# A change to a kernel

A Trainium2 kernel in raw Bass. Each change is traced through the code before it is run; then its result is given, and at the end why.

## The inputs

From the reference program:

~~~python
D_MODEL = 1024
BATCH = 1
SEQ = 128
DEPTH = 2
DEC_BATCH = 1
DEC_SEQ = 512
PAST_LEN = 128
GRID_W = 64
HEAD_DIM = 64
GQA_HEADS = 8
GQA_KV_HEADS = 2
GQA_GROUP = GQA_HEADS // GQA_KV_HEADS
GLA_HEADS = 4
GLA_DK = 64
GLA_DV = 128
GLA_RANK = 16
GLA_TAU = 16.0
GLA_CHUNK = 64
DIFF_HEADS = 4
DIFF_DV = 2 * HEAD_DIM
N_BRANCH = 3
BRANCH_W = 512
FFN_HIDDEN = ((8 * D_MODEL + 3 * 256 - 1) // (3 * 256)) * 256
ROPE_THETA = 10000.0
Q_BLOCK = 128
EPS = 1e-6
SPLIT_SIZES = (
    GQA_HEADS * HEAD_DIM, GQA_KV_HEADS * HEAD_DIM, GQA_KV_HEADS * HEAD_DIM,
    GLA_HEADS * GLA_DK, GLA_HEADS * GLA_DK, GLA_HEADS * GLA_DV, 2 * GLA_RANK, GLA_HEADS * GLA_DV,
    DIFF_HEADS * 2 * HEAD_DIM, DIFF_HEADS * 2 * HEAD_DIM, DIFF_HEADS * DIFF_DV,
    N_BRANCH * D_MODEL,
)
N_IN = sum(SPLIT_SIZES)
kernel_name = 'hybrid_diffusion_gqa_gla_diffattn_step'
~~~

The reference program's inputs, by name, type and shape:

~~~text
x_prompt: float32 [1, 128, 1024]
x_sample: float32 [1, 512, 1024]
c: float32 [1, 1024]
cache_gqa_k: float32 [1, 2, 128, 2, 64]
cache_gqa_v: float32 [1, 2, 128, 2, 64]
state_gla: float32 [1, 2, 2, 4, 64, 128]
cache_diff_k: float32 [1, 2, 128, 4, 2, 64]
cache_diff_v: float32 [1, 2, 128, 4, 128]
c_ctx: float32 [1024]
w_mod: float32 [2, 1024, 6144]
b_mod: float32 [2, 6144]
norm1: float32 [2, 1024]
norm2: float32 [2, 1024]
w_in: float32 [2, 1024, 6944]
gqa_q_norm: float32 [2, 64]
gqa_k_norm: float32 [2, 64]
gla_alpha_up: float32 [2, 2, 16, 256]
gla_alpha_bias: float32 [2, 2, 256]
gla_out_norm: float32 [2, 128]
diff_q_norm: float32 [2, 64]
diff_k_norm: float32 [2, 64]
diff_lambda: float32 [2, 4, 64]
diff_sub_norm: float32 [2, 128]
w_branch: float32 [2, 3, 512, 1024]
w_out: float32 [2, 1024, 1024]
w_ffn_in: float32 [2, 1024, 5632]
w_ffn_out: float32 [2, 2816, 1024]
~~~

## The kernel

This version passes the check below. Parts that the changes do not touch are left out, as marked.

~~~python
import math
from contextlib import ExitStack, contextmanager
import numpy as np
import concourse.bass as bass
from concourse import mybir
F32 = mybir.dt.float32
F32R = mybir.dt.float32r
I32 = mybir.dt.int32
ACT = mybir.ActivationFunctionType
ALU = mybir.AluOpType
AX = mybir.AxisListType
ds = bass.ds
P = 128
D = 1024
KT = D // P
# ... lines 16 to 19 left out
HALF = 320
TILE_AT = [0, 128, 384, 512, 256]
POS = [0, 1, 3, 4, 2]
T = 2 * HALF
# ... lines 24 to 46 left out
        self.sem, self.base, self.local = sem, 0, 0
# ... lines 48 to 80 left out
        self.hH = at("hH", [P, KT, T], 20480, F32R)
        self.hL = at("hL", [P, KT, T], 40960, F32R)
# ... lines 83 to 169 left out
        self.n_x0 = at("n_x0", [P, 4, T], x0 + 10240)
        self.n_x1 = at("n_x1", [P, 4, T], x0 + 30720)
# ... lines 172 to 176 left out
        self.t_high = at("t_high", [P, 3, 4, HALF], x1, F32R)
        self.t_low = at("t_low", [P, 3, 4, HALF], x1 + 15360, F32R)
        self.t_sum = at("t_sum", [P, 3, 4, HALF], x1 + 15360)
# ... lines 180 to 183 left out
    def sem(self, name):
        if name not in self.sems:
            self.sems[name] = self.ctx.enter_context(self.nc.semaphore(name))
        return self.sems[name]
# ... lines 188 to 198 left out
def high_part(nc, m, act, slot, loaded, used=None):
# ... lines 200 to 202 left out
    nc.scalar.activation(m.wH[:, slot, :], m.raw[:, slot, :], ACT.Copy).then_inc(m.sem("high_ready"), 1)
def low_part(nc, m, dve, s, slot):
    dve.wait_ge(m.sem("high_ready"), s + 1)
    nc.vector.tensor_tensor(m.wL[:, slot, :], m.raw[:, slot, :], m.wH[:, slot, :].bitcast(F32),
                            ALU.subtract).then_inc(m.sem("low_ready"), 1)
# ... lines 208 to 214 left out
def next_high(nc, m, act, nxt, *used):
# ... lines 216 to 218 left out
    nc.scalar.activation(m.wH[:, 0, 0:nxt[0]], m.raw[:, 0, 0:nxt[0]], ACT.Copy).then_inc(m.sem("next_high"), 1)
def next_low(engine, m, eng, nxt, to=None):
    eng.wait_ge(m.sem("next_high"), 1)
    engine.tensor_tensor((m.wL[:, 0, :] if to is None else to)[:, 0:nxt[0]], m.raw[:, 0, 0:nxt[0]], m.wH[:, 0, 0:nxt[0]].bitcast(F32),
                            ALU.subtract).then_inc(m.sem("next_low"), 1)
# ... lines 224 to 233 left out
def row_part(nc, m, wh, wl, tt, bank, cols, part):
    nk = SLAB // cols
    k0 = part * nk if nk < KT else 0
    for k in range(nk):
        for q, (a, w) in enumerate(((m.hL, wh), (m.hH, wl), (m.hH, wh))):
# ... lines 239 to 266 left out
def row_tile(nc, m, slot, tt, bank):
    wh = m.wH[:, slot, :].rearrange("p (k c) -> p k c", k=KT)
    wl = m.wL[:, slot, :].rearrange("p (k c) -> p k c", k=KT)
    for k in range(KT):
        for q, (a, w) in enumerate(((m.hL, wh), (m.hH, wl), (m.hH, wh))):
# ... lines 272 to 287 left out
def mod_rows(nc, m, b, bank):
    return nc.scalar.activation(m.mrow[:, b:b + 2, :], m.ps[:, bank:bank + 2, :], ACT.Copy)
# ... lines 290 to 368 left out
def gate_subtract(nc, m, pool, u):
    ke, b = unit_buffers(m, u)[2], m.g_t[u % 3]
    pool.wait_ge(m.sem("softplus"), u + 1)
    nc.gpsimd.tensor_tensor(ke, ke, b[:, :], ALU.subtract).then_inc(m.sem("la_done"), 1)
def gate_to_end(nc, m, pool, u):
# ... lines 374 to 377 left out
    nc.gpsimd.tensor_tensor(ke.rearrange("p (c t) -> p c t", t=CH), cum[:, :, last].broadcast_to([P, NCH, CH]), cum,
                            ALU.subtract).then_inc(m.sem("to_end"), 1)
# ... lines 380 to 391 left out
def gla(nc, m, d, L, nxt):
# ... lines 393 to 398 left out
    with m.block() as block:
# ... lines 400 to 438 left out
        def _(act):
            for u in range(4):
                act.wait_ge(m.sem("ke_turned"), u + 1)
                nc.scalar.activation(m.g_ker[:, u, :, :].rearrange("p t c -> p (t c)"),
                                     m.ps[:, 2 * u:2 * u + 2, :].rearrange("p b c -> p (b c)")[:, 0:T], ACT.Copy
                                     ).then_inc(m.sem("ke_rows"), 1)
            def rows(p):
# ... lines 446 to 448 left out
                nc.scalar.activation(m.gmrow[:, :], m.ps[:, 3, :], ACT.Copy).then_inc(m.sem("mod_rows"), 1)
# ... lines 450 to 480 left out
        def _(pe):
# ... lines 482 to 557 left out
            for a in range(2 * TT):
# ... lines 559 to 563 left out
                elif a == 2:
                    state_steps(3)
                if a in (1, 3, 6):
                    mod((1, 3, 6).index(a) + 1)
                elif a in (2, 4, 7):
                    turn((2, 4, 7).index(a) + 1)
        @block.vector
        def _(dve):
# ... lines 572 to 623 left out
            for a in range(2 * TT):
# ... lines 625 to 628 left out
                elif a == 2:
                    chain(2, range(5, 9))
                elif a == 3:
                    chain(3, range(0, 5))
                elif a == 4:
# ... lines 634 to 641 left out
                if a in (2, 4, 7):
                    add_mod((2, 4, 7).index(a) + 1)
# ... lines 644 to 649 left out
def project_attention(nc, m, d, L):
    WIDE = 512
    slabs = [(C_GQ, WIDE, 0), (C_GQ, WIDE, 1), (C_DQ, WIDE, 0), (C_DQ, WIDE, 1), (C_GK, W256, 1),
             (C_DK, WIDE, 0), (C_DK, WIDE, 1), (C_DV, WIDE, 0), (C_DV, WIDE, 1)]
# ... lines 654 to 666 left out
    def consumed(s):
        if slabs[s][2] == 0:
            return m.sem("half_done"), sum(part == 0 for _, _, part in slabs[:s + 1])
        return m.sem("tile_done"), 5 * group[s] + 5
# ... lines 671 to 673 left out
    with m.block() as block:
# ... lines 675 to 704 left out
        def _(act):
# ... lines 706 to 733 left out
            for s in range(n):
                if s + 1 < n:
                    high(s + 1)
                for tt in range(TT):
                    t = 5 * group[s] + tt
                    if slabs[s][2]:
                        act.wait_ge(m.sem("tile_done"), t + 1)
                        nc.scalar.activation(place(s)[:, :, tt, :],
                                             m.ps[:, t % 6, 0:slabs[s][1]].rearrange("p (b c) -> p b c", c=P),
                                             ACT.Copy).then_inc(m.sem("tile_copied"), 1)
                    if s == 4 and tt == 2:
                        squares(3)
                    for after, buf, b, tiles, stored, _ in turns.get(s, ()):
                        if after == tt:
# ... lines 748 to 750 left out
                            nc.scalar.activation(buf[:, b, 0:tiles, :].rearrange("p t c -> p (t c)"),
                                                 m.ps[:, 6:8, :].rearrange("p b c -> p (b c)")[:, 0:tiles * P], ACT.Copy,
# ... lines 753 to 812 left out
        def _(pe):
            turn = 0
            for s in range(n):
                pe.wait_ge(m.sem("low_ready"), s + 1)
                _, cols, part = slabs[s]
                for tt in range(TT):
# ... lines 819 to 824 left out
                    if part:
                        last.then_inc(m.sem("tile_done"), 1)
                    elif tt == TT - 1:
# ... lines 828 to 842 left out
def attention(nc, m, d, L, nxt):
# ... lines 844 to 900 left out
    with m.block() as block:
# ... lines 902 to 911 left out
        def _(pe):
# ... lines 913 to 942 left out
            def values(s, out):
# ... lines 944 to 954 left out
                elif kind == "diff":
# ... lines 956 to 958 left out
                elif kind == "ctx gqa":
# ... lines 960 to 1007 left out
        def _(act):
# ... lines 1009 to 1021 left out
            def copy(s, c):
                first, n, o, mod, by, _, _ = chunks[c]
                if mod is not None:
# ... lines 1025 to 1027 left out
                    nc.scalar.activation(m.mrow[:, mod % 8 // 2, (mod % 2) * W256:(mod % 2 + 1) * W256],
                                         bank(c)[:, 0:W256], ACT.Copy).then_inc(m.sem("chunk_copied_act"), 1)
                elif by == "act":
                    act.wait_ge(m.sem("chunk_done"), done_of(c))
                    ins = nc.scalar.activation(m.eT[:, s % 2, first:first + n, :].rearrange("p t c -> p (t c)"),
                                               bank(c)[:, 0:n * P], ACT.Copy)
                    if o is not None:
                        _, qt, j = steps[o]
                        ins = nc.scalar.activation(m.rq[:, j, POS[qt], :], bank(c)[:, n * P:(n + 1) * P], ACT.Copy)
# ... lines 1037 to 1155 left out
def merge(nc, m, d, L, nxt):
# ... lines 1157 to 1159 left out
    with m.block() as block:
# ... lines 1161 to 1175 left out
        def _(act):
# ... lines 1177 to 1180 left out
            def high(dp, s):
                slot = s % 2
                act.wait_ge(m.sem(f"slab_loaded{slot}"), dp * 48 + 16 * (s // 2 + 1))
                act.wait_ge(m.sem("tile_done"), dp * 12 + 2 * s + 2)
                n = SLAB if slot == 0 else 1024
                nc.scalar.activation(m.wH[:, slot, 0:n], m.raw[:, slot, 0:n], ACT.Copy).then_inc(m.sem("high_ready"), 1)
            for t in range(12):
                if t < 4:
                    nc.scalar.activation(m.oH[:, t, :], m.rq[:, t, :, :].rearrange("p t c -> p (t c)"), ACT.Copy
# ... lines 1190 to 1193 left out
                nc.scalar.activation(halves(m.oH[:, t, :]), m.ps[:, 2 * pair:2 * pair + 2, 0:HALF], ACT.Copy
# ... lines 1195 to 1197 left out
            def split(ks):
                for k in ks:
                    act.wait_ge(m.sem("mixed"), 4 * (k // 2 + 1))
                    nc.scalar.activation(m.hH[:, k, :], m.mix[:, k, :], ACT.Copy).then_inc(m.sem("mix_high"), 1)
            def round_(dp, first, last):
                for i in range(3):
                    if not (first and i == 0):
                        high(dp, 2 * i + 1)
                    for c in range(2):
                        act.wait_ge(m.sem("tile_done"), dp * 12 + 4 * i + c + 1 + 4)
# ... lines 1208 to 1210 left out
                    if last and i == 2:
                        act.wait_ge(m.sem("next_loaded0"), nxt[2])
                        act.wait_ge(m.sem("tile_done"), 12 * pairs + 2)
                        for b in range(4):
                            nc.scalar.activation(ring_block(m.ring_high, b, 4), block_raw(m, 0, nxt[0], b // 2, b % 2),
                                                 ACT.Copy).then_inc(m.sem("next_high"), 1)
# ... lines 1217 to 1225 left out
            for b in range(2):
                nc.scalar.activation(ring_block(m.ring_high, 4 + b, 4), block_raw(m, 1, nxt[0], 0, b), ACT.Copy
                                     ).then_inc(m.sem("next_high"), 1)
        @block.vector
        def _(dve):
# ... lines 1231 to 1236 left out
            def low(dp, s):
# ... lines 1238 to 1240 left out
                nc.vector.tensor_tensor(m.wL[:, slot, 0:n], m.raw[:, slot, 0:n], m.wH[:, slot, 0:n].bitcast(F32),
                                        ALU.subtract).then_inc(m.sem("low_ready"), 1)
            for t in range(12):
# ... lines 1244 to 1246 left out
                if t < 4:
                    ins = nc.vector.tensor_tensor(m.oL[:, t, :], m.rq[:, t, :, :].rearrange("p t c -> p (t c)"), high,
                                                  ALU.subtract)
                else:
                    ins = nc.vector.tensor_tensor(halves(m.oL[:, t, :]), m.ps[:, 2 * pair:2 * pair + 2, 0:HALF],
                                                  halves(high), ALU.subtract)
# ... lines 1253 to 1259 left out
            def split(ks):
                for k in ks:
                    dve.wait_ge(m.sem("mix_high"), k + 1)
                    nc.vector.tensor_tensor(m.hL[:, k, :], m.mix[:, k, :], m.hH[:, k, :].bitcast(F32),
                                            ALU.subtract).then_inc(m.sem("mix_low"), 1)
            def round_(dp, first, last):
                for i in range(3):
                    if not (first and i == 0):
                        low(dp, 2 * i + 1)
                    if last and i == 2:
                        for b in range(4):
                            dve.wait_ge(m.sem("next_high"), b + 1)
                            nc.vector.tensor_tensor(ring_block(m.ring_low, b, 4), block_raw(m, 0, nxt[0], b // 2, b % 2),
                                                    ring_block(m.ring_high, b, 4).bitcast(F32), ALU.subtract
# ... lines 1274 to 1277 left out
                    for c in range(2):
                        dve.wait_ge(m.sem("tile_done"), dp * 12 + 4 * i + 2 + c + 1 + 4)
# ... lines 1280 to 1293 left out
            for b in range(2):
                dve.wait_ge(m.sem("next_high"), 5 + b)
                nc.vector.tensor_tensor(ring_block(m.ring_low, 4 + b, 4), block_raw(m, 1, nxt[0], 0, b),
                                        ring_block(m.ring_high, 4 + b, 4).bitcast(F32), ALU.subtract
# ... lines 1298 to 1300 left out
        def _(pe):
            pe.sem_inc(m.sem("tile_done"), 4)
            steps = [(c, k) for c in range(2) for k in range(KT)]
            for t in range(4, 12):
# ... lines 1305 to 1318 left out
                for c, k in steps[2 * t - 8:2 * t - 6]:
                    last = transposed_tile(nc, m, 0, c * P, W256, KT, m.hH, m.hL, 0, c, [k])
                    if k == KT - 1:
                        last.then_inc(m.sem("tile_done"), 1)
            pe.wait_ge(m.sem("turned_low"), 12)
            def round_(dp, first):
                for i in range(3):
                    if not (first and i == 0):
                        pe.wait_ge(m.sem("low_ready"), dp * 6 + 2 * i + 3)
                        for c in range(2):
                            pe.wait_ge(m.sem("gates_ready"), dp * 6 + 2 * i + c + 1)
                            transposed_tile(nc, m, 0, c * P, W256, KT, m.hH, m.hL, 0, c).then_inc(m.sem("tile_done"), 1)
                    pe.wait_ge(m.sem("low_ready"), dp * 6 + 2 * i + 4)
                    for c in range(2):
                        pe.wait_ge(m.sem("gated"), dp * 6 + 2 * i + c + 1)
                        transposed_tile(nc, m, 1, c * P, W256, 4, m.oH, m.oL, 4 * i, 2 + c).then_inc(m.sem("tile_done"), 1)
# ... lines 1335 to 1339 left out
            for k in range(KT):
                pe.wait_ge(m.sem("mix_low"), k + 1)
                for c in range(2):
                    w, kk = 2 * c + k // 4, k % 4
                    wh, wl = ring_block(m.ring_high, w, 4), ring_block(m.ring_low, w, 4)
                    for q, (x, a) in enumerate(((wl, m.hH), (wh, m.hL), (wh, m.hH))):
# ... lines 1346 to 1366 left out
OUT, IN, SEVEN, BACK, COLS, ROWS = "w_out", "w_ffn_in", "w_ffn_in by seven", "w_ffn_out", "w_in columns", "w_in rows"
# ... lines 1368 to 1399 left out
    before = {}
    for x in bank:
        old = [y for y in bank if bank[y] // 2 == bank[x] // 2 - 4]
        before[x] = max(old) if old else None
# ... lines 1404 to 1421 left out
    to = m.slot_raw[n % 3][:, 0:slab_size(slab)].rearrange("p (k c) -> p k c", k=nk)
# ... lines 1423 to 1425 left out
        to = m.slot_raw[n % 3].rearrange("p (k c) -> p k c", k=4)
# ... lines 1427 to 1434 left out
def high_slab(nc, m, act, n, slab, loaded):
    size = slab_size(slab)
    act.wait_ge(m.sem(f"slab_loaded{n % 3}"), loaded)
    nc.scalar.activation(m.slot_high[n % 3][:, 0:size], m.slot_raw[n % 3][:, 0:size], ACT.Copy
                         ).then_inc(m.sem("w_high"), 1)
def low_slab(nc, m, dve, n, slab):
    size = slab_size(slab)
    dve.wait_ge(m.sem("w_high"), n + 1)
    nc.vector.tensor_tensor(m.slot_low[n % 3][:, 0:size], m.slot_raw[n % 3][:, 0:size],
                            m.slot_high[n % 3][:, 0:size].bitcast(F32), ALU.subtract
# ... lines 1445 to 1464 left out
def copy_gla_tile(nc, m, act, slab, c, bank, done):
    kind, _, _, s = slab
    act.wait_ge(m.sem("tile_done"), done)
    if kind == ROWS:
        dst = m.lv if s < 2 else m.lg
        nc.scalar.activation(dst[:, c, :], m.ps[:, bank, :], ACT.Copy if s < 2 else ACT.Silu
                             ).then_inc(m.sem("tile_copied"), 1)
    else:
        nc.scalar.activation(halves(m.lr[:, :] if s == 4 else m.lT[:, s + c, :]), m.ps[:, bank:bank + 2, 0:HALF], ACT.Copy,
# ... lines 1474 to 1482 left out
def head(nc, m, d):
    slabs = gla_slabs()
    N = len(slabs)
    at_load = loads_of(slabs)
    order8 = [0, 4, 1, 5, 2, 6, 3, 7]
    tiles, z_tiles, _, _, bank, before = number_tiles(slabs, {})
    lr_copied = tiles[1][0] + 1
    with m.block() as block:
        @block.sync
        def _(sp):
# ... lines 1493 to 1504 left out
            for n in range(1, N):
# ... lines 1506 to 1508 left out
                elif n > 2:
                    if slabs[n - 3][0] == ROWS and slabs[n - 3][3] % 2 == 0:
                        sp.wait_ge(m.sem("half_done"), slabs[n - 3][3] // 2 + 1)
                    else:
                        sp.wait_ge(m.sem("tile_done"), tiles[n - 3][-1] + 1)
# ... lines 1514 to 1518 left out
        def _(pool):
# ... lines 1520 to 1532 left out
            pool.wait_ge(m.sem("tile_done"), 2)
# ... lines 1534 to 1536 left out
        def _(act):
# ... lines 1538 to 1558 left out
            def rows(p):
# ... lines 1560 to 1562 left out
                nc.scalar.activation(m.head_row[:, p % 2, :], m.ps[:, 6 + p % 2, :], ACT.Copy).then_inc(m.sem("mod_rows"), 1)
            rows(0)
            high_slab(nc, m, act, 0, slabs[0], at_load[0])
            for p in range(4):
# ... lines 1567 to 1569 left out
                for k in (2 * p, 2 * p + 1):
# ... lines 1571 to 1578 left out
                    nc.scalar.activation(m.hH[:, k, :], m.x_n[:, k, :], ACT.Copy).then_inc(m.sem("h_high"), 1)
# ... lines 1580 to 1603 left out
        def _(dve):
# ... lines 1605 to 1625 left out
            for p in range(4):
# ... lines 1627 to 1641 left out
                for k in (2 * p, 2 * p + 1):
                    dve.wait_ge(m.sem("h_high"), k + 1)
                    nc.vector.tensor_tensor(m.hL[:, k, :], m.x_n[:, k, :], m.hH[:, k, :].bitcast(F32), ALU.subtract
                                            ).then_inc(m.sem("h_low"), 1)
# ... lines 1646 to 1657 left out
            done = order.step(nc.vector.tensor_tensor(m.nlam[:, :, 2:3], m.nlam[:, :, 3:4], m.nlam[:, :, 2:3], ALU.subtract))
# ... lines 1659 to 1661 left out
            for n in range(N):
# ... lines 1663 to 1665 left out
                for u, t in zip(z_after(slabs[n]), z_tiles[n]):
                    dve.wait_ge(m.sem("tile_done"), t + 1)
# ... lines 1668 to 1673 left out
        def _(pe):
# ... lines 1675 to 1709 left out
            def dense(p):
                for k in (2 * p, 2 * p + 1):
                    pe.wait_ge(m.sem("h_low"), k + 1)
                    for c in range(2):
                        last = slab_tile(nc, m, 0, c, W256, KT, m.hH, m.hL, c, k)
                        if k == KT - 1:
                            last.then_inc(m.sem("tile_done"), 1)
# ... lines 1717 to 1730 left out
            for n in range(1, N):
                pe.wait_ge(m.sem("w_low"), n + 1)
                for c, t in enumerate(tiles[n]):
# ... lines 1734 to 1741 left out
                    else:
                        for k in range(KT):
                            last = slab_tile(nc, m, n, c, W256, KT, m.hH, m.hL, bank[t] // 2, k)
                    last.then_inc(m.sem("tile_done"), 1)
                for u, t in zip(z_after(slabs[n]), z_tiles[n]):
                    pe.wait_ge(m.sem("tile_copied"), max(before[t] + 1, lr_copied))
                    pe.wait_ge(m.sem("gla_params"), 6 * 16)
                    gate_z(nc, m, u, bank[t] // 2).then_inc(m.sem("tile_done"), 1)
A11, A12, A21, A22, S1, S2, S3, S4 = range(8)
FACTOR = {"P1": A11, "P2": A12, "P3": S4, "P4": A22, "P5": S1, "P6": S2, "P7": S3}
BANK = {"P1": 0, "P6": 0, "P7": 0, "P4": 0, "P2": 1, "P5": 2, "P3": 2}
def tail_slabs(more):
    slabs = [(OUT, 0, KT, s) for s in range(4)]
    for f0, nf in ((0, 8), (8, 8), (16, 6)):
        slabs += [(IN if f0 + f < 2 else SEVEN, f0, KT, f) for f in range(nf)]
        slabs += [(BACK, f0, nf, s) for s in range(4)]
    return slabs + (gla_slabs() if more else [])
def load_tail_slab(sp, m, d, L, n, slab, sem):
# ... lines 1760 to 1765 left out
    to = m.raw[:, n % 2, 0:nk * W256].rearrange("p (k c) -> p k c", k=nk)
    if kind == OUT:
        sp.dma_start(to, k_tiles(d["w_out"], L, s * W256, W256)).then_inc(sem, 16)
    elif kind in (IN, SEVEN):
# ... lines 1770 to 1772 left out
    elif kind == BACK:
# ... lines 1774 to 1785 left out
class TailPlan:
    def __init__(self, slabs, norms):
        self.events, self.banks, self.waits, self.z = [], {}, {}, []
        self.blocks, self.first, self.first_block, self.last_block = [], [], {}, {}
# ... lines 1790 to 1799 left out
        def block(n, what, half, key):
            self.first_block.setdefault(n, len(self.blocks))
            self.last_block[n] = len(self.blocks)
            self.blocks.append((n, what, half, key))
        for n, slab in enumerate(slabs):
            kind, f0, nk, s = slab
            begins, ends = kind == SEVEN and slabs[n - 1][0] != SEVEN, kind == BACK and s == 0
# ... lines 1807 to 1811 left out
            per_slot[n % 2] += 32 if kind in (IN, SEVEN) else 16
            self.at_load.append(per_slot[n % 2])
            tiles = {ROWS: TT, COLS: 1 if s == 4 else 2}.get(kind, 2)
            if kind == SEVEN:
                take((n, 0), [(2 * pair + j) % 8 for j in range(3)])
                pair += 2
                here = [(n, "P1")] + ([] if begins else [(n - 1, "P4"), (n - 1, "P3")]) + \
                    [(n, p) for p in ("P2", "P6", "P5", "P7")]
# ... lines 1820 to 1827 left out
                self.freed[n, "P2"] = freed
                last[self.banks[n, 0][1]] = ("tile_freed", freed)
            elif kind == ROWS:
# ... lines 1831 to 1842 left out
            else:
# ... lines 1844 to 1848 left out
                for c in range(tiles):
# ... lines 1850 to 1854 left out
                    elif kind == IN:
# ... lines 1856 to 1874 left out
            self.events.append({key: ev + i for i, key in enumerate(here)})
# ... lines 1876 to 1879 left out
            for u in z_after(slab):
                copied += 1
                take(("z", u), [2 * pair % 8, 2 * pair % 8 + 1])
                free(("z", u), "tile_copied", copied)
                self.z[n].append((u, ev, copied, pair % 4))
                pair, ev = pair + 1, ev + 1
# ... lines 1886 to 1895 stand in the diff
    def pair(self, key):
        return self.banks[key][0] // 2
    def index(self, n, what, half=0):
        return next(b for b in range(self.first_block[n], self.last_block[n] + 1) if self.blocks[b][:3] == (n, what, half))
def tail(nc, m, d, L):
    more = L + 1 < DEPTH
    slabs = tail_slabs(more)
    N = len(slabs)
    norms = {4: 0}
    if more:
        norms[N - 7] = 1
# ... lines 1907 to 1913 stand in the diff
    for n, slab in enumerate(slabs):
        if slab[0] in (IN, SEVEN):
            f_of[n] = count
            count += 1
    seven = [n for n in range(N) if slabs[n][0] == SEVEN]
    def n_x(j, k):
        return (m.n_x0 if k < 4 else m.n_x1)[:, k % 4, :] if j == 0 else m.n_x[:, k % 4, :]
    def used(b):
        return m.sem("tile_done"), plan.blocks[b - 8][3] + 1
    def block_source(b):
        n, what, half, _ = plan.blocks[b]
        if slabs[n][0] != SEVEN:
            return block_raw(m, n, slabs[n], what, half)
        if what in (A11, A12, A22):
            return block_raw(m, n, slabs[n], int(what == A22), int(what != A11))
        if what in (S1, S2):
            return (m.f_s1 if what == S1 else m.f_s2)[:, :].rearrange("p (k c) -> p k c", k=4)
        return ring_block(m.ring_sum, b, 4)
    def summed(b):
        n, what, _, _ = plan.blocks[b]
        if slabs[n][0] != SEVEN or what in (A11, A12, A22):
            return 0
        return 4 * seven.index(n) + {S1: 1, S2: 2, S3: 3, S4: 4}[what]
    with m.block() as block:
        @block.sync
        def _(sp):
            for j in range(2):
                sp.sem_inc(m.sem(f"slab_loaded{j}"), 16)
            for n in range(2, N):
                sp.wait_ge(m.sem("w_low"), (plan.index(n - 2, A22) if slabs[n - 2][0] == SEVEN else plan.last_block[n - 2]) + 1)
                load_tail_slab(sp, m, d, L + (slabs[n][0] in (COLS, ROWS)), n, slabs[n], m.sem(f"slab_loaded{n % 2}"))
                if more and n == N - 4:
                    sp.wait_ge(m.sem("tile_done"), plan.event[N - 7, 1] + 1)
# ... lines 1947 to 1950 left out
        def _(pool):
            order = Signal(m.sem("pool_order"))
            def norm(j):
# ... lines 1954 to 1966 left out
                for i, k in enumerate(on_pool):
                    pool.wait_ge(m.sem("h_high"), KT * j + k + 1)
                    nc.gpsimd.tensor_tensor(m.hL[:, k, :], n_x(j, k), m.hH[:, k, :].bitcast(F32), ALU.subtract
                                            ).then_inc(m.sem("h_low_pool"), 1)
            norm(0)
            if more:
                norm(1)
                pool.wait_ge(m.sem("tile_done"), plan.event[N - 7, 1] + 1)
# ... lines 1975 to 1977 left out
        def _(act):
            def highs(event):
                for b in plan.highs_at.get(event, ()):
                    n = plan.blocks[b][0]
# ... lines 1982 to 1987 left out
                    nc.scalar.activation(ring_block(m.ring_high, b, src.shape[1], src.shape[2]), src, ACT.Copy
                                         ).then_inc(m.sem("w_high"), 1)
            def norm(j, which):
# ... lines 1991 to 1994 left out
                act.wait_ge(m.sem("sums_done"), j + 1)
                nc.scalar.activation(m.n_st[:, 0:5], m.ps[:, b, 256:261], ACT.Sqrt,
                                     bias=m.cst[:, K_LAM + 4:K_LAM + 5]).then_inc(m.sem("std"), 1)
                for k in range(KT):
                    if k in on_act:
# ... lines 2000 to 2004 left out
                        act.wait_ge(m.sem("shifted_act"), 4 * j + on_act.index(k) + 1)
                    else:
                        act.wait_ge(m.sem("shifted_dve"), 4 * j + k // 2 + 1)
                    nc.scalar.activation(m.hH[:, k, :], n_x(j, k), ACT.Copy).then_inc(m.sem("h_high"), 1)
# ... lines 2009 to 2012 left out
            def copy_bank(n, what):
                f, to = f_of[n], {"P1": m.f_p[:, :], "P6": m.f_q[:, f_of[n] % 2, :], "P7": m.f_r[:, :]}[what]
                act.wait_ge(m.sem("tile_done"), plan.event[n, what] + 1)
                if what == "P1" and f > 2:
                    act.wait_ge(m.sem("a_summed"), 2 * (f - 3) + 1)
                elif what == "P6" and f > 3:
                    act.wait_ge(m.sem("a_summed"), 2 * (f - 4) + 2)
                elif what == "P7" and f > 2:
                    act.wait_ge(m.sem("u_summed"), f - 2)
                nc.scalar.activation(to, m.ps[:, plan.banks[n, 0][0], 0:HALF], ACT.Copy
                                     ).then_inc(m.sem({"P1": "p_copied", "P6": "q_copied", "P7": "r_copied"}[what]), 1)
            def g_high(n):
                f, s = f_of[n], slabs[n][3]
                act.wait_ge(m.sem("multiplied"), f + 1)
                nc.scalar.activation(m.gH[:, s, :], m.f_u[:, f % 2, :], ACT.Copy).then_inc(m.sem("g_high"), 1)
# ... lines 2028 to 2030 left out
            for n, slab in enumerate(slabs):
                kind, _, _, s = slab
                events = plan.events[n]
                if kind in (OUT, BACK):
                    if kind == BACK and s == 0:
                        highs(events[n - 1, "P4"])
                        silu_half(n - 1, 1)
                        highs(events[n - 1, "P3"])
                        g_high(n - 1)
                    highs(events[n, 0])
                    if n + 1 in norms:
                        norm(norms[n + 1], (1, 0)[norms[n + 1]])
                    highs(events[n, 1])
                elif kind == IN:
                    f = f_of[n]
                    act.wait_ge(m.sem("tile_done"), events[n, 0] + 1)
                    pair = plan.pair((n, 0))
                    nc.scalar.activation(halves(m.f_a[:, f % 2, :]), m.ps[:, 2 * pair:2 * pair + 2, 0:HALF], ACT.Silu
                                         ).then_inc(m.sem("silu"), 1)
                    highs(events[n, 0])
                    highs(events[n, 1])
                    g_high(n)
                    if f == 0:
                        for i, t in enumerate((0, 2, 1)):
# ... lines 2055 to 2065 stand in the diff
                            copy_bank(x, what)
                        elif what == "P3":
                            silu_half(x, 1)
                        elif what == "P2":
                            silu_half(x, 0)
# ... lines 2071 to 2076 stand in the diff
                            copy_gla_tile(nc, m, act, slab, c, plan.banks[n, c][0], event + 1)
                            if kind == ROWS and s == 1 and c in (1, 3):
                                gate_exps(nc, m, act, c // 2)
                        highs(event)
                    for u, event, copied, pair in plan.z[n]:
                        gate_abs(nc, m, act, u, pair)
                        gate_soft(nc, m, act, u, copied)
# ... lines 2084 to 2091 left out
        def _(dve):
            order = Signal(m.sem("dve_order"))
            def lows(event):
                sums(event)
                for b in plan.lows_at.get(event, ()):
# ... lines 2097 to 2099 left out
                    nc.vector.tensor_tensor(ring_block(m.ring_low, b, nk, cols), src,
                                            ring_block(m.ring_high, b, nk, cols).bitcast(F32), ALU.subtract
                                            ).then_inc(m.sem("w_low"), 1)
            def sums(event):
                for b in plan.sums_at.get(event, ()):
                    n, what, _, _ = plan.blocks[b]
                    if slabs[n][0] != SEVEN or what not in (S2, S3, S4):
# ... lines 2107 to 2109 left out
                    i, done = seven.index(n), m.sem("w_summed")
                    dve.wait_ge(m.sem(f"slab_loaded{n % 2}"), plan.at_load[n])
                    if what == S2:
                        if i:
                            dve.wait_ge(m.sem("w_low"), plan.index(seven[i - 1], S1) + 1)
                        nc.vector.tensor_tensor(s1, a21, a22, ALU.add).then_inc(done, 1)
                        dve.wait_ge(done, 4 * i + 1)
                        nc.vector.tensor_tensor(s2, s1, a11, ALU.subtract).then_inc(done, 1)
                        continue
                    dve.wait_ge(*used(b))
                    if what == S3:
                        nc.vector.tensor_tensor(ring_block(m.ring_sum, b, 4), a11, a21, ALU.subtract).then_inc(done, 1)
                    else:
                        dve.wait_ge(done, 4 * i + 2)
                        nc.vector.tensor_tensor(ring_block(m.ring_sum, b, 4), a12, s2, ALU.subtract).then_inc(done, 1)
            def h_low(j, k):
                dve.wait_ge(m.sem("h_high"), KT * j + k + 1)
                nc.vector.tensor_tensor(m.hL[:, k, :], n_x(j, k), m.hH[:, k, :].bitcast(F32), ALU.subtract
                                        ).then_inc(m.sem("h_low_dve"), 1)
            def norm(j, which):
                dve.wait_ge(m.sem("std"), j + 1)
                nc.vector.reciprocal(m.n_st[:, 5:10], m.n_st[:, 0:5]).then_inc(m.sem("rstd"), 1)
                dve.wait_ge(m.sem("rstd_spread"), j + 1)
                b = plan.banks["norm", j][0]
                spread = m.ps[:, b:b + 2, :].rearrange("p b c -> p (b c)")[:, 0:T]
# ... lines 2135 to 2143 stand in the diff
                        dve.wait_ge(m.sem("x_normed"), KT * j + k + 1)
                        shift(nc.vector, m, which, k, n_x(j, k)).then_inc(m.sem("shifted_dve"), 1)
# ... lines 2146 to 2151 stand in the diff
                nc.vector.tensor_tensor(m.gL[:, s, :], m.f_u[:, f % 2, :], m.gH[:, s, :].bitcast(F32), ALU.subtract
                                        ).then_inc(m.sem("g_low"), 1)
            def product(n, what):
                return m.ps[:, plan.banks[n, 0][BANK[what]], 0:HALF]
            def add_a(n, h):
                f, what = f_of[n], ("P2", "P3")[h]
                dve.wait_ge(m.sem("tile_done"), plan.event[n, what] + 1)
# ... lines 2159 to 2168 left out
            def add_u(n):
# ... lines 2170 to 2172 left out
                nc.vector.tensor_tensor(m.f_u[:, f % 2, HALF:T], m.f_r[:, :], product(n, "P5"), ALU.add
                                        ).then_inc(m.sem("u_summed"), 1)
            def multiply_first(n):
                f = f_of[n]
                dve.wait_ge(m.sem("tile_done"), plan.event[n, "P4"] + 1)
# ... lines 2178 to 2189 left out
            for n, slab in enumerate(slabs):
                kind, _, _, s = slab
                events = plan.events[n]
                if kind in (OUT, BACK):
                    if kind == BACK and s == 0:
                        add_u(n - 1)
                        multiply_first(n - 1)
                        lows(events[n - 1, "P4"])
                        add_a(n - 1, 1)
                        lows(events[n - 1, "P3"])
                        multiply_second(n - 1)
                        g_low(n - 1)
                    for c in range(2):
                        event = events[n, c]
                        dve.wait_ge(m.sem("tile_done"), event + 1)
# ... lines 2205 to 2222 stand in the diff
                    dve.wait_ge(m.sem("tile_done"), events[n, 1] + 1)
                    pair = plan.pair((n, 1))
# ... lines 2225 to 2250 stand in the diff
                            add_u(n - 1)
                        elif what == "P4":
                            multiply_first(x)
                        elif what == "P3":
                            add_a(x, 1)
                        elif what == "P2":
                            add_a(x, 0)
                            if (n - 1, "P3") in events:
                                multiply_second(n - 1)
# ... lines 2260 to 2265 stand in the diff
                    for u, event, _, pair in plan.z[n]:
                        dve.wait_ge(m.sem("tile_done"), event + 1)
                        gate_min(nc, m, dve, u, pair)
                    for u in z_after(slab):
                        gate_cumulate(nc, m, dve, u)
        @block.tensor
        def _(pe):
# ... lines 2273 to 2275 left out
            def half_tile(n, c, half, aH, aL, ks=None):
                nk = slabs[n][2]
                b = plan.index(n, c, half)
# ... lines 2279 to 2289 left out
            def norm(j, n):
# ... lines 2291 to 2296 left out
                                                m.cst[:, K_ONE:K_ONE + 1], start=(part == 0 and c == 0),
                                                stop=(part == 2), skip_group_check=True)
                last.then_inc(m.sem("sums_done"), 1)
                pe.wait_ge(m.sem("rstd"), j + 1)
                spread_rstd(nc, m, b, [c * P for c in range(TT)]).then_inc(m.sem("rstd_spread"), 1)
                for c in range(2):
# ... lines 2303 to 2311 stand in the diff
                            last.then_inc(m.sem("tile_done"), 1)
            def product(n, what):
                b, f = plan.index(n, FACTOR[what]), f_of[n]
                pe.wait_ge(m.sem("w_low"), b + 1)
                if f == 2 and what in ("P6", "P4"):
                    pe.wait_ge(m.sem("t_low"), {"P6": 3, "P4": 4}[what])
                if what == "P6":
                    pe.wait_ge(m.sem("p_copied"), f - 1)
                elif what == "P7":
                    pe.wait_ge(m.sem("q_copied"), f - 1)
                elif what == "P4":
                    pe.wait_ge(m.sem("r_copied"), f - 1)
                elif what == "P3":
                    pe.wait_ge(m.sem("u_summed"), f - 1)
                wh, wl = ring_block(m.ring_high, b, 4), ring_block(m.ring_low, b, 4)
                aH, aL = ({"P1": buf[:, 0:4, 0:HALF], "P2": buf[:, 4:8, 0:HALF], "P3": buf[:, 4:8, HALF:T],
                           "P4": buf[:, 0:4, HALF:T], "P5": t_buf[:, 0, :, :], "P6": t_buf[:, 1, :, :],
                           "P7": t_buf[:, 2, :, :]}[what] for buf, t_buf in ((m.hH, m.t_high), (m.hL, m.t_low)))
                first = what in ("P1", "P2", "P5")
# ... lines 2331 to 2335 left out
                last.then_inc(m.sem("tile_done"), 1)
            pe.sem_inc(m.sem("tile_done"), 2)
            for n, slab in enumerate(slabs):
# ... lines 2339 to 2343 left out
                elif kind == SEVEN:
                    wait_free((n, 0))
                    for x, what in plan.events[n]:
                        product(x, what)
                elif kind == BACK and s == 0:
                    for c in range(2):
                        wait_free((n, c))
                    for k in range(nk):
# ... lines 2352 to 2355 left out
                        for c in range(2):
                            last = half_tile(n, c, 2 * k // nk, m.gH, m.gL, [k % (nk // 2)])
                            if k == nk - 1:
                                last.then_inc(m.sem("tile_done"), 1)
                elif kind == ROWS:
                    b = plan.first_block[n]
                    pe.wait_ge(m.sem("w_low"), b + 4)
                    for c in range(TT):
                        wait_free((n, c))
                        for k in range(4):
                            wh, wl = (ring_block(buf, b + k, 1, BLK)[:, 0, :] for buf in (m.ring_high, m.ring_low))
                            for q, (a, w) in enumerate(((m.hL, wh), (m.hH, wl), (m.hH, wh))):
# ... lines 2368 to 2370 left out
                        last.then_inc(m.sem("tile_done"), 1)
                else:
                    aH, aL = (m.gH, m.gL) if kind == BACK else (m.hH, m.hL)
                    for c in range(len(plan.events[n])):
# ... lines 2375 to 2377 left out
                        last.then_inc(m.sem("tile_done"), 1)
                for u, _, _, pair in plan.z[n]:
# ... lines 2380 to 2382 left out
                    gate_z(nc, m, u, pair).then_inc(m.sem("tile_done"), 1)
# ... lines 2384 to 2469 left out
~~~

## The check

Each version is built for the chip and then run in the instruction-level simulator with its race detector on. The run must end, and the outputs must be finite and agree with the reference within bounds. A version can fail by a data race, a semaphore race, a deadlock, NaN or inf, wrong values, a read of memory that it has not written, or a refusal by the build. The simulator fills memory that was never written with NaN and refuses most reads of bytes that still belong to an earlier tile. The race detector takes semaphore waits and drains, with what follows from them, as order. Queue order serves between TensorE's matmuls and transposes, except in the row-tile case below; on another engine it does not order a compute instruction's write after an earlier compute instruction's read, whatever the distance. It also counts as data races, when nothing orders them, two engines on one PSUM bank and 32-partition quadrant, reads included; two matmuls from different row tiles of one tiling mode into one bank and quadrant; and two Pool instructions in which different Q7 cores both read or both write the same 16 partitions, the cores being counted from each operand's start partition. A wait on an engine's compute instruction covers its earlier compute instructions. Most reads of SBUF or PSUM bytes last written under another tensor's name are refused, padding included.

## Change 1, to the kernel above

~~~diff
--- before.py
+++ after.py
@@ -1886,10 +1886,11 @@
         at = {key: e for events in self.events for key, e in events.items()}
         self.blocks = [(n, what, half, at[key]) for n, what, half, key in self.blocks]
         self.event = at
-        self.sums_at, self.highs_at, self.lows_at = (self.due(lead) for lead in (8, 7, 6))
-    def due(self, lead):
+        self.sums_at, self.highs_at, self.lows_at = (self.due(slabs, lead) for lead in (8, 7, 6))
+    def due(self, slabs, lead_of_products):
         at, ready = {}, -1
         for b in range(6, len(self.blocks)):
+            lead = lead_of_products if slabs[self.blocks[b][0]][0] == SEVEN else 8
             ready = max(ready, self.blocks[b - lead][3]) if b >= lead else -1
             at.setdefault(ready, []).append(b)
         return at
@@ -1907,7 +1908,7 @@
     plan = TailPlan(slabs, norms)
     x_slabs = [range(4), range(N - 11, N - 7)] if more else [range(4)]
     x_freed = [[plan.x_freed[n, c] for n in at for c in range(2)] for at in x_slabs]
-    on_pool = [1, 2, 3, 5, 6, 7]
+    on_pool = [1, 2, 3, 5, 6]
     on_dve = [k for k in range(KT) if k not in on_pool]
     on_act = [1, 3, 5, 7]
     f_of, count = {}, 0
@@ -2055,11 +2056,6 @@
                             act.wait_ge(m.sem("t_summed"), i + 1)
                             nc.scalar.activation(m.t_high[:, t, :, :], m.t_sum[:, t, :, :], ACT.Copy
                                                  ).then_inc(m.sem("t_high"), 1)
-                    else:
-                        act.wait_ge(m.sem("tile_done"), events[n, 1] + 1)
-                        act.wait_ge(m.sem("t_summed"), 4)
-                        nc.scalar.activation(m.hH[:, 0:4, HALF:T], m.n_x0[:, :, HALF:T], ACT.Copy
-                                             ).then_inc(m.sem("t_high"), 1)
                 elif kind == SEVEN:
                     for (x, what), event in events.items():
                         if what in ("P1", "P6", "P7"):
@@ -2071,6 +2067,10 @@
                         if what == "P6" and (n - 1, "P3") in events:
                             g_high(n - 1)
                         highs(event)
+                        if n == seven[0] and what == "P6":
+                            act.wait_ge(m.sem("t_summed"), 4)
+                            nc.scalar.activation(m.hH[:, 0:4, HALF:T], m.n_x0[:, :, HALF:T], ACT.Copy
+                                                 ).then_inc(m.sem("t_high"), 1)
                 else:
                     for (_, c), event in events.items():
                         if kind == COLS or s % 2:
@@ -2135,9 +2135,9 @@
                 for k in range(KT):
                     if j and k >= 4:
                         if k - 4 in on_pool:
-                            dve.wait_ge(m.sem("h_low_pool"), 6 * j + on_pool.index(k - 4) + 1)
+                            dve.wait_ge(m.sem("h_low_pool"), len(on_pool) * j + on_pool.index(k - 4) + 1)
                         else:
-                            dve.wait_ge(m.sem("h_low_dve"), 2 * j + on_dve.index(k - 4) + 1)
+                            dve.wait_ge(m.sem("h_low_dve"), len(on_dve) * j + on_dve.index(k - 4) + 1)
                     nc.vector.tensor_tensor(n_x(j, k), m.xT[:, k, :], spread, ALU.mult
                                             ).then_inc(m.sem("x_normed"), 1)
                     if k not in on_act:
@@ -2146,6 +2146,7 @@
                     if k - 1 in on_dve:
                         h_low(j, k - 1)
                 dve.sem_inc(m.sem("tile_freed"), 1)
+                h_low(j, KT - 1)
             def g_low(n):
                 f, s = f_of[n], slabs[n][3]
                 dve.wait_ge(m.sem("g_high"), f + 1)
@@ -2205,18 +2206,15 @@
                         add_gated(nc, m, 2 * s + c, 16 if kind == OUT else 40, plan.pair((n, c)), m.sem("tile_freed"))
                         if c and n + 1 in norms:
                             norm(norms[n + 1], (1, 0)[norms[n + 1]])
-                            if n == 3:
-                                dve.wait_ge(m.sem("h_high"), KT)
-                                dve.wait_ge(m.sem("sums_done"), 1)
-                                b12 = m.n_x0[:, :, HALF:T]
-                                nc.vector.tensor_tensor(m.t_sum[:, 0, :, :], b12, m.n_x0[:, :, 0:HALF], ALU.subtract
-                                                        ).then_inc(m.sem("t_summed"), 1)
-                                nc.vector.tensor_tensor(m.t_sum[:, 2, :, :], m.n_x1[:, :, HALF:T], b12, ALU.subtract
-                                                        ).then_inc(m.sem("t_summed"), 1)
-                                dve.wait_ge(m.sem("t_summed"), 1)
-                                nc.vector.tensor_tensor(m.t_sum[:, 1, :, :], m.n_x1[:, :, HALF:T], m.t_sum[:, 0, :, :],
-                                                        ALU.subtract).then_inc(m.sem("t_summed"), 1)
                         lows(event)
+                    if n == 3:
+                        dve.wait_ge(m.sem("h_high"), KT)
+                        dve.wait_ge(m.sem("sums_done"), 1)
+                        b12 = m.n_x0[:, :, HALF:T]
+                        nc.vector.tensor_tensor(m.t_sum[:, 0, :, :], b12, m.n_x0[:, :, 0:HALF], ALU.subtract
+                                                ).then_inc(m.sem("t_summed"), 1)
+                        nc.vector.tensor_tensor(m.t_sum[:, 2, :, :], m.n_x1[:, :, HALF:T], b12, ALU.subtract
+                                                ).then_inc(m.sem("t_summed"), 1)
                 elif kind == IN:
                     f = f_of[n]
                     dve.wait_ge(m.sem("silu"), f + 1)
@@ -2225,26 +2223,20 @@
                     nc.vector.tensor_tensor(halves(m.f_u[:, f % 2, :]), halves(m.f_a[:, f % 2, :]),
                                             m.ps[:, 2 * pair:2 * pair + 2, 0:HALF], ALU.mult).then_inc(m.sem("multiplied"), 1)
                     dve.sem_inc(m.sem("tile_freed"), 2)
+                    if f == 0:
+                        dve.wait_ge(m.sem("t_summed"), 1)
+                        nc.vector.tensor_tensor(m.t_sum[:, 1, :, :], m.n_x1[:, :, HALF:T], m.t_sum[:, 0, :, :],
+                                                ALU.subtract).then_inc(m.sem("t_summed"), 1)
                     lows(events[n, 0])
                     lows(events[n, 1])
                     g_low(n)
                     if f == 0:
                         for i, t in enumerate((0, 2, 1)):
-                            if t == 1:
-                                dve.wait_ge(m.sem("h_low_pool"), 6)
-                                dve.wait_ge(m.sem("h_low_dve"), 2)
-                                dve.wait_ge(m.sem("t_summed"), 3)
-                                nc.vector.tensor_tensor(m.n_x0[:, :, HALF:T], m.n_x1[:, :, 0:HALF], m.t_sum[:, 1, :, :],
-                                                        ALU.subtract).then_inc(m.sem("t_summed"), 1)
                             dve.wait_ge(m.sem("t_high"), i + 1)
-                            dve.wait_ge(m.sem("t_summed"), (3, 3, 4)[i])
+                            dve.wait_ge(m.sem("t_summed"), 3)
                             nc.vector.tensor_tensor(m.t_low[:, t, :, :], m.t_sum[:, t, :, :],
                                                     m.t_high[:, t, :, :].bitcast(F32), ALU.subtract
                                                     ).then_inc(m.sem("t_low"), 1)
-                    else:
-                        dve.wait_ge(m.sem("t_high"), 4)
-                        nc.vector.tensor_tensor(m.hL[:, 0:4, HALF:T], m.n_x0[:, :, HALF:T],
-                                                m.hH[:, 0:4, HALF:T].bitcast(F32), ALU.subtract).then_inc(m.sem("t_low"), 1)
                 elif kind == SEVEN:
                     for (x, what), event in events.items():
                         if what == "P1" and (n - 1, "P3") in events:
@@ -2260,6 +2252,17 @@
                         if what == "P5" and (n - 1, "P3") in events:
                             g_low(n - 1)
                         lows(event)
+                        if n == seven[0] and what == "P2":
+                            dve.wait_ge(m.sem("h_low_pool"), len(on_pool))
+                            dve.wait_ge(m.sem("h_low_dve"), len(on_dve))
+                            dve.wait_ge(m.sem("t_summed"), 3)
+                            nc.vector.tensor_tensor(m.n_x0[:, :, HALF:T], m.n_x1[:, :, 0:HALF], m.t_sum[:, 1, :, :],
+                                                    ALU.subtract).then_inc(m.sem("t_summed"), 1)
+                        elif n == seven[0] and what == "P5":
+                            dve.wait_ge(m.sem("t_high"), 4)
+                            nc.vector.tensor_tensor(m.hL[:, 0:4, HALF:T], m.n_x0[:, :, HALF:T],
+                                                    m.hH[:, 0:4, HALF:T].bitcast(F32), ALU.subtract
+                                                    ).then_inc(m.sem("t_low"), 1)
                 else:
                     for event in events.values():
                         lows(event)
@@ -2303,9 +2306,9 @@
                     wait_free((n, c))
                 for k in range(KT):
                     if k in on_pool:
-                        pe.wait_ge(m.sem("h_low_pool"), 6 * j + on_pool.index(k) + 1)
+                        pe.wait_ge(m.sem("h_low_pool"), len(on_pool) * j + on_pool.index(k) + 1)
                     else:
-                        pe.wait_ge(m.sem("h_low_dve"), 2 * j + on_dve.index(k) + 1)
+                        pe.wait_ge(m.sem("h_low_dve"), len(on_dve) * j + on_dve.index(k) + 1)
                     for c in range(2):
                         last = half_tile(n, c, k // 4, m.hH, m.hL, [k % 4])
                         if k == KT - 1:
~~~

### Trace

1. Hunks in order.
   - `due` takes `slabs`. SEVEN blocks keep leads 8/7/6 and all others get 8 (`sums_at`, `highs_at`, `lows_at`).
   - `on_pool` drops k=7, so `on_dve` becomes [0, 4, 7].
   - ACT: the fourth `t_high` activation (`hH[:, 0:4, HALF:T]` from `n_x0`) moves from IN f=1 to `seven[0]`, "P6".
   - DVE norm: the constants 6 and 2 become `len(on_pool)`=5 and `len(on_dve)`=3, and `h_low(j, KT - 1)` is added after the loop.
   - DVE n==3: the `t_sum` 0 and 2 subtractions move behind both `lows(event)` calls.
   - DVE IN f==0: `t_sum[:, 1]` is computed after the multiply. The `n_x0` overwrite leaves the t==1 arm, and the f=1 `hL` write leaves too.
   - DVE SEVEN: at "P2" of `seven[0]` the `n_x0` overwrite, and at "P5" the `hL` write.
   - PE norm: the same constants.

2. Leads. `tail_slabs` gives OUT n=0..3, IN n=4,5 and SEVEN from n=6. OUT and IN have four blocks each, so slab 6 begins at block 24. Ring slot b%8 is free after the event of b-8, and `used(b)` names that event. Lead 8 is therefore the earliest legal point. `ready = max(ready, ...)` keeps the block order when the lead moves from 6 to 8 and back, and SEVEN blocks keep their own leads.

3. Blocks 6 and 7 (slab 1, not SEVEN) have b < lead = 8 for `lows_at` and go to key -1. Under lead 6 they were under the events of blocks 0 and 1. Does DVE ever call `lows(-1)`? The place before the slab loop lies in lines 2178 to 2189, left out. ACT needed key -1 already for block 6 (lead 7). For DVE this stays open, since nothing printed decides it.

4. Could the raw ring deadlock? Highs of slab n in the four-block region are due at the event of block 4n-8. The load of slab n waits for `w_low` of block 4n-5, whose low is due at the event of block 4n-13. That is earlier. For the BACK slab behind SEVEN blocks B..B+6, the load needs A22 of slab n-2. With SEVEN leads unchanged its low is due at about block B-5, before highs at B-1. No cycle shows.

5. `h_low` counts. For j=0, DVE in the loop does k=0 (at k=1) and k=4 (at k=5), then k=7 after the loop: 3 increments. Pool does 1, 2, 3, 5, 6: 5 increments. PE for k=7 waits 3*0+2+1=3. For j=1, k=4 waits on `h_low_dve` 3+0+1=4, given by `h_low(1, 0)` at k=1. k=7 waits on `h_low_pool` 5+2+1=8, given by Pool's k=3. `h_low(j, 7)` waits for `h_high` 8j+8. ACT gives that from `shifted_act`, since 7 is in `on_act`, and that does not depend on this DVE instruction. The counts agree.

6. `t_sum` 0 and 2 at n=3 keep `h_high` >= 8 and `sums_done` >= 1. The second `lows(event)` call, now also ahead of them, waits for `w_high`, which ACT gives after its own norm, so nothing loops. At n=4 DVE waits `t_summed` >= 1 and writes `t_sum[:, 1]`, the third increment. ACT's `t_high` loop waits 1, 2, 3 for t = 0, 2, 1. These match.

7. The DVE t_low loop at n=4 runs by hand:
   - i=0, t=0: writes `t_low[:, 0]` from `t_sum[:, 0]`.
   - i=1, t=2: writes `t_low[:, 2]`.
   - i=2, t=1: waits `t_high` >= 3 and `t_summed` >= 3, then writes `t_low[:, 1, :, :]` from `t_sum[:, 1, :, :]`.

   Where do these tensors lie? `m.t_low = at("t_low", [P, 3, 4, HALF], x1 + 15360, F32R)` and `m.t_sum = at("t_sum", [P, 3, 4, HALF], x1 + 15360)`. Same offset, same shape, both 4-byte elements. Element for element, the write is in place. Row 1 occupies bytes x1+15360+5120 up to x1+15360+10240 under either name.

8. So who reads `t_sum[:, 1]` afterwards? In the old code the t==1 arm first issued `n_x0[:, :, HALF:T] = n_x1[:, :, 0:HALF] - t_sum[:, 1]` and only then overwrote row 1 with `t_low[:, 1]`. In the new code this subtraction stands under `if n == seven[0] and what == "P2"`, at n=6. DVE's program order is n=4 t_low loop, n=5, then n=6 P1, P2. Nothing between rewrites `t_sum`: the only writers of that name are the three subtractions at n=3 and n=4.

9. Do the waits there help? `h_low_pool` >= 5, `h_low_dve` >= 3 and `t_summed` >= 3 protect readers of `n_x0` and the production of `t_sum[:, 1]`. They say nothing of the overwrite. The read meets bytes last written under the name `t_low`, on every schedule, since both instructions sit in the same DVE stream with the write first. That is a refused read. Were it allowed, `n_x0` would become `n_x1` minus a tiny residual, and P4 (reading `hH[:, 0:4, HALF:T]`) would be wrong in value.

10. Is that pair also unordered, which would make it a race first? On DVE a read after a write needs a wait. At n=5 DVE's multiply comes after all of n=4 and increments `multiplied`. ACT's `g_high` waits on that, and DVE's `g_low(5)` waits `g_high` >= 2. A wait on that later DVE instruction covers the `t_low` write. The pair is ordered, so the name of the bytes decides, not a race.

11. Remaining moves. The ACT `hH[:, 0:4, HALF:T]` write at P6 of slab 6 must follow PE reads of that region in IN slabs 4 and 5. DVE's P2 work waits `tile_done` for P2 of slab 6 through `add_a`, and ACT waits `t_summed` >= 4 behind it, so those reads are over. P1 and P2 read `0:HALF` only. DVE's `hL` write waits `t_high` >= 4, which carries the same order. PE's P4 of f==2 waits `t_low` >= 4 and belongs to slab 7's events, while DVE supplies it at P5 of slab 6; no cycle. P6 waits `t_low` >= 3, supplied at n=4.

12. Weighing: the lead change for blocks 6 and 7 rests on an unseen line, while the moved subtraction's fault is closed by printed lines and certain on every schedule. It is met in the first layer's tail at slab 6. The forecast is a refusal of DVE's read of `m.t_sum[:, 1, :, :]`, whose bytes then belong to `t_low`.

Verdict before the run: it reads memory that it has not written, or goes out of bounds (chance of passing: 3 in 100).

### Result

The version read memory that it had not written, or went out of bounds.

~~~text
RuntimeError: Attempt to read data for sbuf tensor t_sum_186 (id: 143) accessed memory that's potentially conflicting with
  - t_low_185 (line 183, 
~~~

## Trying a fix

Steps 7 to 9 already found this fault. The message's refused `t_sum_186` (id 143) is the moved subtraction's `m.t_sum[:, 1, :, :]`; the conflicting `t_low_185` is the in-place write at n=4. The message is cut after "line 183,". A repair must put that read before the write and order both by a wait.

~~~diff
--- before.py
+++ after.py
@@ -2233,6 +2233,12 @@
                     if f == 0:
                         for i, t in enumerate((0, 2, 1)):
+                            if t == 1:
+                                dve.wait_ge(m.sem("h_low_pool"), len(on_pool))
+                                dve.wait_ge(m.sem("h_low_dve"), len(on_dve))
+                                dve.wait_ge(m.sem("t_summed"), 3)
+                                nc.vector.tensor_tensor(m.n_x0[:, :, HALF:T], m.n_x1[:, :, 0:HALF], m.t_sum[:, 1, :, :],
+                                                        ALU.subtract).then_inc(m.sem("t_summed"), 1)
                             dve.wait_ge(m.sem("t_high"), i + 1)
-                            dve.wait_ge(m.sem("t_summed"), 3)
+                            dve.wait_ge(m.sem("t_summed"), (3, 3, 4)[i])
                             nc.vector.tensor_tensor(m.t_low[:, t, :, :], m.t_sum[:, t, :, :],
                                                     m.t_high[:, t, :, :].bitcast(F32), ALU.subtract
@@ -2253,11 +2259,5 @@
                             g_low(n - 1)
                         lows(event)
-                        if n == seven[0] and what == "P2":
-                            dve.wait_ge(m.sem("h_low_pool"), len(on_pool))
-                            dve.wait_ge(m.sem("h_low_dve"), len(on_dve))
-                            dve.wait_ge(m.sem("t_summed"), 3)
-                            nc.vector.tensor_tensor(m.n_x0[:, :, HALF:T], m.n_x1[:, :, 0:HALF], m.t_sum[:, 1, :, :],
-                                                    ALU.subtract).then_inc(m.sem("t_summed"), 1)
-                        elif n == seven[0] and what == "P5":
+                        if n == seven[0] and what == "P5":
                             dve.wait_ge(m.sem("t_high"), 4)
                             nc.vector.tensor_tensor(m.hL[:, 0:4, HALF:T], m.n_x0[:, :, HALF:T],
~~~

Row 1 of `t_sum` is now read before `t_low` takes its bytes, and `t_summed` >= 4 orders the write after that read. The count reaches 4 at n=4, so it no longer orders ACT's `hH` write after slabs 4 and 5; `copy_bank` at P6 waits `tile_done` for P6 and does. The `h_low` counts of 5 and 3 come from the first norm. What remains is a fault past slab 6 in the new leads or in the left-out lines, so a pass is likely but not certain. Chance of passing: 80 in 100.

The patched version passed the check.

The run confirms that the patched version builds and passes; it was not run on a chip. The patch cures the fault by moving the read, not by quieting the check. It gives up one part of the change, the delay of the `n_x0` subtraction to slab 6, and keeps the rest. The restored `(3, 3, 4)[i]` was not tested alone, so the run does not prove it. The sentence before the patch, on what a repair must do, is too strict: giving `t_low` or `t_sum` bytes of its own would also remove the overwrite, though the printed lines do not show whether there is room.

## Why change 1 failed

The rule that decides comes from the check's text: most reads of SBUF or PSUM bytes last written under another tensor's name are refused. Before the change, the `t == 1` arm did the subtraction ahead of the in-place write, and `(3, 3, 4)[i]` made the write wait for it.

A chip would be harmed (not run). By the code's addresses, the subtraction would take the low residual instead of the sum, and P4 would multiply the wrong result, with no error.

The trace in hindsight. Steps 7 to 9 decided it, and step 10 correctly separates the fault from a race.

Step 3 rested on left-out lines. The patched version keeps the lead of 8 and passes, which settles that doubt for the check, as it does the cycles doubted in step 4 and the counts 5 and 3 in step 5.

The moves of `hH` and `hL` in step 11 stand too, but the order that step 11 draws from `t_summed` >= 4 does not carry over, since that count is now reached at n=4. In the patched version `copy_bank` at P6 keeps ACT's `hH` write behind the reads in slabs 4 and 5, and `t_high` >= 4 passes that order to the `hL` write.

To carry over. When a change delays a read of a buffer, look for any other tensor that covers some of the bytes read, whatever its start address, and check whether a write under that name now falls before the read. Waits on the producer of the value do not protect it from that overwrite.
